# A change to a kernel

A Trainium2 kernel in Tile. Each change is traced through the code before it is run; then its result is given, and at the end why.

## The inputs

From the reference program:

~~~python
D_MODEL = 1024
BATCH = 1
SEQ = 512
DEPTH = 1
ATTN_GROUPS = ((128, 1), (512, 4), (2048, 16))
N_ATTN_GROUPS = len(ATTN_GROUPS)
HEADS_PER_GROUP = 6
ATTN_HEADS = N_ATTN_GROUPS * HEADS_PER_GROUP
HEAD_DIM = 64
ATTN_WIDTH = ATTN_HEADS * HEAD_DIM
ATTN_OUT_WIDTH = HEADS_PER_GROUP * HEAD_DIM
REL_BUCKETS = 32
REL_MAX_DISTANCE = 2048
POOL_WINDOWS = (2, 4, 8, 16)
POOL_WIDTH = D_MODEL
POOL_GROUP = POOL_WIDTH // len(POOL_WINDOWS)
SSD_INNER = D_MODEL
SSD_HEAD_DIM = 64
SSD_HEADS = SSD_INNER // SSD_HEAD_DIM
SSD_GROUPS = 2
SSD_STATE = 128
SSD_CONV = 4
SSD_CHUNK = 128
SSD_XBC = SSD_INNER + 2 * SSD_GROUPS * SSD_STATE
D_FF = 2816
FFN_CONV = 3
N_BRANCH = 3
NORM_EPS = 1e-6
IN_SPLIT_SIZES = (ATTN_WIDTH, ATTN_WIDTH, ATTN_WIDTH, POOL_WIDTH, SSD_INNER, SSD_XBC, SSD_HEADS, N_BRANCH * D_MODEL)
IN_WIDTH = sum(IN_SPLIT_SIZES)
kernel_name = "hybrid_gated_dilattn_pool_ssd_trunk"
~~~

The reference program's inputs, by name, type and shape:

~~~text
x: float32 [1, 512, 1024]
rel_bias: float32 [32, 18]
ln1_g: float32 [1, 1024]
w_in: float32 [1, 1024, 10128]
b_gate: float32 [1, 3072]
w_a: float32 [1, 384, 1024]
pool_w: float32 [1, 4, 256, 256]
pool_scale: float32 [1, 1024]
w_b: float32 [1, 1024, 1024]
ssd_conv_w: float32 [1, 4, 1536]
ssd_conv_b: float32 [1, 1536]
ssd_dt_bias: float32 [1, 16]
ssd_a_log: float32 [1, 16]
ssd_d: float32 [1, 16]
ssd_norm_w: float32 [1, 1024]
w_c: float32 [1, 1024, 1024]
w_o: float32 [1, 1024, 1024]
ln2_g: float32 [1, 1024]
ffn_w_up: float32 [1, 1024, 5632]
ffn_conv_w: float32 [1, 3, 5632]
ffn_conv_b: float32 [1, 5632]
ffn_w_down: float32 [1, 2816, 1024]
final_g: float32 [1024]
~~~

## The kernel

This version passes the check below.

~~~python
import math
from contextlib import ExitStack
import numpy as np
import concourse.bass as bass
import concourse.tile as tile
from concourse import mybir
from concourse._compat import with_exitstack
F32 = mybir.dt.float32
F32R = mybir.dt.float32r
AF = mybir.ActivationFunctionType
OP = mybir.AluOpType
AX = mybir.AxisListType
P = 128
S = 512
D = 1024
KD = D // P
EPS = 1e-6
HEADS = 6
DH = 64
AW = 1152
GROUPS = ((128, 1), (512, 4), (2048, 16))
BUCKETS = 32
MAXDIST = 2048
NEG = -1e30
SH = 16
DFF = 2816
KF = DFF // P
C_Q, C_K, C_V = 0, AW, 2 * AW
C_POOL = 3 * AW
C_Z = C_POOL + D
C_XBC = C_Z + D
C_DT = C_XBC + 1536
C_GATE = C_DT + SH
R_OFF = (0, 384, 640)
R_LEN = (384, 256, 256)
R_ALL = 896
STEPS = (1, 1, 4)
def _bucket(dist):
    half = BUCKETS // 2
    if dist < half:
        return dist
    large = half + int(math.log(dist / half) / math.log(MAXDIST / half) * (BUCKETS - half))
    return min(large, BUCKETS - 1)
def _constants():
    eye = np.eye(P, dtype=np.float32)
    tri = np.triu(np.ones((P, P), np.float32))
    hot = np.zeros((BUCKETS + 1, R_ALL), np.float32)
    for (window, dil), off, n, zero, step in zip(GROUPS, R_OFF, R_LEN, (255, 127, 127), STEPS):
        for j in range(n):
            rel = (zero - j) // step
            if (zero - j) % step == 0 and 0 <= rel <= window // dil:
                hot[_bucket(rel * dil), off + j] = 1.0
            else:
                hot[BUCKETS, off + j] = NEG
    ramp = np.ones((4, 16), np.float32)
    for g in range(4):
        w = 2 << g
        for t in range(w):
            ramp[g, t] = w / (t + 1.0)
    return {"c_eye": eye, "c_tri": tri, "c_hot": hot, "c_ramp": ramp}
class Job:
    def __init__(self, parts, k, c, body):
        self.parts, self.k, self.c, self.body = parts, k, c, body
        self.raw = self.split = None
        self.late = self.short = False
@with_exitstack
def trunk(ctx: ExitStack, tc, out, x, rel_bias, ln1_g, w_in, b_gate, w_a, pool_w, pool_scale, w_b,
          ssd_conv_w, ssd_conv_b, ssd_dt_bias, ssd_a_log, ssd_d, ssd_norm_w, w_c, w_o, ln2_g,
          ffn_w_up, ffn_conv_w, ffn_conv_b, ffn_w_down, final_g, c_eye, c_tri, c_hot, c_ramp):
    nc = tc.nc
    act, dve, pool, pe, sp = nc.scalar, nc.vector, nc.gpsimd, nc.tensor, nc.sync
    x, w_in, w_a, w_b, w_c, w_o = x[0], w_in[0], w_a[0], w_b[0], w_c[0], w_o[0]
    w_up, w_down = ffn_w_up[0], ffn_w_down[0]
    out = out[0]
    cpool = ctx.enter_context(tc.tile_pool(name="const", bufs=1))
    rows = ctx.enter_context(tc.tile_pool(name="rows", bufs=1))
    wraw = ctx.enter_context(tc.tile_pool(name="wraw", bufs=2))
    wspl = ctx.enter_context(tc.tile_pool(name="wspl", bufs=2))
    upool = ctx.enter_context(tc.tile_pool(name="upool", bufs=1))
    big = ctx.enter_context(tc.tile_pool(name="big", bufs=NBIG))
    alp = ctx.enter_context(tc.tile_pool(name="alp", bufs=6))
    ypool = ctx.enter_context(tc.tile_pool(name="ypool", bufs=2))
    tiny = ctx.enter_context(tc.tile_pool(name="tiny", bufs=8))
    psum = ctx.enter_context(tc.tile_pool(name="psum", bufs=4, space=bass.MemoryType.PSUM))
    dram = ctx.enter_context(tc.tile_pool(name="dram", bufs=1, space=bass.MemoryType.DRAM))
    if ORDERED:
        ctx.enter_context(tc.manual_schedule(engines=ORDERED))
    def T(name, dt=F32, shape=(P, S)):
        return big.tile(list(shape), dt, name=name, tag="t")
    def A(name):
        return alp.tile([P, S], F32, name=name, tag="al")
    def MM(name):
        return psum.tile([P, S], F32, name=name, tag="mm")
    def SM(name):
        return psum.tile([P, S], F32, name=name, tag="sm")
    def small(name, shape, dt=F32):
        return tiny.tile(list(shape), dt, name=name, tag="tiny")
    eye = cpool.tile([P, P], F32, name="eye")
    tri = cpool.tile([P, P], F32, name="tri")
    ones = cpool.tile([P, P], F32, name="ones")
    waiting, running = [], []
    second = []
    def flush():
        while second:
            second.pop(0)()
    def step():
        flush()
        for it in list(running):
            try:
                next(it)
            except StopIteration:
                running.remove(it)
        if waiting:
            it = waiting.pop(0)
            running.append(it)
            try:
                next(it)
            except StopIteration:
                running.remove(it)
    def after(n, it):
        for _ in range(n):
            yield
        yield from it
    def finish():
        while waiting or running:
            step()
    def fetch(job, cuts=1):
        raw = job.raw = wraw.tile([P, job.k, job.c], F32, name="raw", tag="raw")
        at = 0
        for src in job.parts:
            n = src.shape[-1] // cuts
            for i in range(cuts):
                sp.dma_start(raw[:, :, at:at + n], src[:, :, i * n:(i + 1) * n])
                at += n
    def split(job, cuts=1, later=False, eng=None, halves=False):
        k, c = job.k, job.c
        h = wspl.tile([P, k, c], F32R, name="wh", tag="wh")
        l = wspl.tile([P, k, c], F32R, name="wl", tag="wl")
        w = c // cuts
        job.split = h, l
        def high(i):
            o = slice(i * w, (i + 1) * w)
            act.copy(h[:, :, o], job.raw[:, :, o])
        def low(i):
            o = slice(i * w, (i + 1) * w)
            (eng or dve).tensor_tensor(l[:, :, o], job.raw[:, :, o], h[:, :, o].bitcast(F32),
                                       OP.subtract)
        def lows():
            for i in range(cuts):
                low(i)
                yield
        if halves:
            high(0)
            low(0)
            second.append(lambda: (high(1), low(1)))
            return
        for i in range(cuts):
            high(i)
        if later:
            return lows()
        for _ in lows():
            pass
    def wsrc(w, k0, k1, c0, c1):
        return w[k0 * P:k1 * P, c0:c1].rearrange("(k p) c -> p k c", p=P)
    def mm3(ps, wh, wl, xh, xl, ks, first=True, last=True, flip=False):
        n, total = 0, 3 * len(ks)
        for a, b in ((wh, xh), (wh, xl), (wl, xh)):
            for k in ks:
                l, r = (b(k), a(k)) if flip else (a(k), b(k))
                pe.matmul(ps, l, r, start=first and n == 0, stop=last and n == total - 1)
                n += 1
    def chunk_a(ps, ws, j, xh, xl, ks, lo=0, hi=S, k0=0):
        wh, wl = ws
        mm3(ps[:, lo:hi], lambda k: wh[:, k0 + k, j * P:(j + 1) * P],
            lambda k: wl[:, k0 + k, j * P:(j + 1) * P],
            lambda k: xh(k)[:, lo:hi], lambda k: xl(k)[:, lo:hi], ks)
    def jobs_a(w, c0, count, xh, xl, nk, evac, width=256):
        per = width // P
        for i in range(0, count, per):
            def body(ws, i=i):
                for j in range(per):
                    ps = MM("pa")
                    chunk_a(ps, ws, j, xh, xl, range(nk))
                    evac(i + j, ps)
                    if nk > 4 or j % 2:
                        step()
            yield Job([wsrc(w, 0, nk, c0 + i * P, c0 + i * P + width)], nk, width, body)
    def jobs_b(parts_of, c, xh, xl, nk, evac, kstep=4, mk=None, blocks=range(4), tail=0,
               turn_over=False):
        acc = {}
        starts = list(range(0, nk, kstep))
        held = []
        def use(k0, k1, ws, tb):
            wh, wl = ws
            mm3(acc[tb][:, :c], lambda k: wh[:, k - k0, :], lambda k: wl[:, k - k0, :],
                lambda k: xh(k, tb), lambda k: xl(k, tb), range(k0, k1),
                k0 == 0, k1 == nk, flip=True)
        for n, k0 in enumerate(starts):
            k1 = min(nk, k0 + kstep)
            def body(ws, n=n, k0=k0, k1=k1):
                if n == 0:
                    for tb in blocks:
                        acc[tb] = (mk or MM)("pb")
                late = n >= len(starts) - tail
                if late:
                    held.append((k0, k1, ws))
                if late and n < len(starts) - 1:
                    return
                for tb in blocks:
                    for a in (held if late else [(k0, k1, ws)]):
                        use(*a, tb)
                    if k1 == nk:
                        evac(tb, acc[tb])
                    if tb % 2:
                        step()
            job = Job(parts_of(k0, k1), k1 - k0, c, body)
            job.short = len(blocks) < 4
            if turn_over and n == len(starts) - 1:
                job.late = True
                def body(ws, job=job, inner=body):
                    late_split.append(job.prepare(later=True))
                    inner(ws)
                job.body = body
            yield job
    def rstd_of(ss, cols, n):
        sq, v, r, t, r2 = (small(nme, [P, cols]) for nme in ("sq", "v", "r", "rt", "r2"))
        dve.tensor_scalar(v, ss, 1.0 / n, EPS, OP.mult, OP.add)
        act.activation(sq, v, AF.Sqrt)
        dve.reciprocal(r, sq)
        if cols == 1:
            dve.scalar_tensor_tensor(t, r, v, r, OP.mult, OP.mult)
        else:
            dve.tensor_mul(t, r, r)
            dve.tensor_mul(t, t, v)
        dve.tensor_scalar(t, t, -0.5, 1.5, OP.mult, OP.add)
        dve.tensor_mul(r2, t, r)
        return r2
    def squares(eng, src, ss):
        junk = T("junk")
        if eng is act:
            act.activation(junk, src, AF.Square, accum_out=ss)
        else:
            dve.scalar_tensor_tensor(junk, src, 1.0, src, OP.mult, OP.mult, accum_out=ss)
    def grow(src):
        g = rows.tile([P, D], F32, name="grow", tag="grow")
        sp.dma_start(g, src.partition_broadcast(P))
        return g
    def norm_turn(us, uh, ul, tb):
        for h in range(2):
            ps = SM("uT")
            for j in range(4):
                pe.transpose(ps[:, j * P:(j + 1) * P], us[h][:, j * P:(j + 1) * P], eye)
            pv = ps.rearrange("p (j t) -> p j t", j=4)
            hh = uh[:, 4 * h:4 * h + 4, tb * P:(tb + 1) * P]
            act.copy(hh, pv)
            dve.tensor_sub(ul[:, 4 * h:4 * h + 4, tb * P:(tb + 1) * P], pv, hh.bitcast(F32))
    def norm_early(t, g):
        ss, v0, xg = small("ss", [P, 1]), cpool.tile([P, 1], F32, name=f"v0_{len(V0)}"), T("xg")
        squares(act, t, ss)
        dve.tensor_scalar(v0, ss, 1.0 / D, EPS, OP.mult, OP.add)
        pool.tensor_tensor(xg, t, g[:, :S], OP.mult)
        V0.append(v0)
        return v0, xg
    def norm_late(t, g, v0, outs):
        ss, v, sq, r, rt = (small(n, [P, 1]) for n in ("ss", "v", "sq", "r", "rt"))
        squares(act, t, ss)
        xg = T("xg")
        dve.tensor_tensor(xg, t, g[:, S:], OP.mult)
        dve.scalar_tensor_tensor(v, ss, 1.0 / D, v0, OP.mult, OP.add)
        act.activation(sq, v, AF.Sqrt)
        yield xg
        dve.reciprocal(r, sq)
        dve.scalar_tensor_tensor(rt, r, v, r, OP.mult, OP.mult)
        dve.tensor_scalar(rt, rt, -0.5, 1.5, OP.mult, OP.add)
        for o, src in outs(xg):
            dve.tensor_scalar(o, src, r, rt, OP.mult, OP.mult)
    V0 = []
    uh = upool.tile([P, KD, S], F32R, name="uh", tag="uh")
    ul = upool.tile([P, KD, S], F32R, name="ul", tag="ul")
    def uhk(k):
        return uh[:, k, :]
    def ulk(k):
        return ul[:, k, :]
    def columns(specs, name):
        total = sum(n for _, n in specs)
        r = T(name + "r")
        c = cpool.tile([P, total], F32, name=name)
        at, offs = 0, []
        for src, n in specs:
            sp.dma_start(r[at:at + n, :P], src)
            offs.append(at)
            at += n
        def turn():
            ps = SM(name + "p")
            pe.transpose(ps[:, :total], r[:total, :P], eye[:total, :total])
            dve.tensor_copy(c, ps[:, :total])
        return c, offs, turn
    bias = []
    def bias_rows():
        relb, hot = T("relb"), [T(f"hot{i}") for i in range(2)]
        dve.memset(relb[:, :18], 1.0)
        sp.dma_start(relb[:BUCKETS, :18], rel_bias)
        sp.dma_start(hot[0][:BUCKETS + 1, :S], c_hot[:, :S])
        sp.dma_start(hot[1][:BUCKETS + 1, :R_ALL - S], c_hot[:, S:])
        def part(tiles, lo, n):
            i = lo // S
            return tiles[i][:, lo - i * S:lo - i * S + n]
        def rows():
            rv = [T(f"rv{i}") for i in range(2)]
            rd = dram.tile([HEADS, R_ALL], F32, name="rdram")
            ps_r = [SM("psr0"), SM("psr1")]
            for g, (off, n) in enumerate(zip(R_OFF, R_LEN)):
                lo = off
                while lo < off + n:
                    m = min(off + n, (lo // S + 1) * S) - lo
                    pe.matmul(part(ps_r, lo, m)[:HEADS], relb[:BUCKETS + 1, 6 * g:6 * g + 6],
                              part(hot, lo, m)[:BUCKETS + 1], start=True, stop=True)
                    lo += m
            for i in range(2):
                m = (S, R_ALL - S)[i]
                dve.tensor_copy(rv[i][:HEADS, :m], ps_r[i][:HEADS, :m])
                sp.dma_start(rd[:, i * S:i * S + m], rv[i][:HEADS, :m])
            for i in range(6):
                b = T(f"b{i}")
                spans = ((0, 256, 0),) if i < 3 else ((1, P, 0), (2, P, 256))
                for g, width, at in spans:
                    src = bass.AP(tensor=rd.tensor, offset=rd.offset + R_OFF[g] + 2 * (i % 3) * R_ALL,
                                  ap=[[1, P], [R_ALL, 2], [1, width]])
                    sp.dma_start(b[:, at:at + 2 * width].rearrange("p (h c) -> p h c", h=2), src)
                bias.append(b)
            return
            yield
        return rows
    def bias_of(g, h):
        if g == 0:
            return bias[h // 2][:, (h % 2) * 256:(h % 2) * 256 + 256]
        o = 256 * (g - 1) + (h % 2) * P
        return bias[3 + h // 2][:, o:o + P]
    def perm(ap, g):
        return ap if g == 0 else ap.rearrange("p (j r) -> p r j", r=4)
    def grouped(ap, g):
        return ap.rearrange("p (r j) -> p r j", r=4)[:, :, ::-1]
    def blocked(ap, g):
        return ap.rearrange("p (r j) -> p r j", r=4) if g == 0 else perm(ap, g)
    def plain(ap, g):
        return ap if g == 0 else ap.rearrange("p (r j) -> p r j", r=4)
    dtr = cpool.tile([P, 4, SH], F32, name="dtr")
    V, QK, OT, NM, LS = {}, {}, {}, {}, {}
    def v_jobs(g):
        extra = SH if g == 0 else 0
        def parts(k0, k1):
            c = C_V + 384 * g
            r = [wsrc(w_in, k0, k1, c, c + 384)]
            if extra:
                r.append(wsrc(w_in, k0, k1, C_DT, C_DT + SH))
            return r
        def evac(tb, ps):
            t = T(f"v{g}")
            (act.copy if tb % 2 else dve.tensor_copy)(t[:, :384], ps[:, :384])
            if extra:
                dve.tensor_copy(dtr[:, tb, :], ps[:, 384:400])
            if g == 0:
                V[g, tb] = t
                return
            if tb == 0:
                for n in range(4):
                    V[g, n] = T(f"vr{g}")
            for n in range(4):
                sp.dma_start(V[g, n][32 * tb:32 * tb + 32, :384], t[n:P:4, :384])
        return jobs_b(parts, 384 + extra, lambda k, tb: uh[:, k, tb * P:(tb + 1) * P],
                      lambda k, tb: ul[:, k, tb * P:(tb + 1) * P], KD, evac)
    def qk_jobs(g):
        for i in range(3):
            def body(ws, i=i):
                for j, which in enumerate("qk"):
                    ps = MM("pqk")
                    chunk_a(ps, ws, j, uhk, ulk, range(KD))
                    t = T(f"{which}{g}")
                    if which == "q":
                        act.mul(grouped(t, g), blocked(ps, g), 0.125)
                    else:
                        dve.tensor_copy(plain(t, g), perm(ps, g))
                    QK[which, g, i] = t
                    step()
            cq, ck = C_Q + 384 * g + i * P, C_K + 384 * g + i * P
            yield Job([wsrc(w_in, 0, KD, cq, cq + P), wsrc(w_in, 0, KD, ck, ck + P)], KD, 256, body)
    def attend(g):
        nm = cpool.tile([P, 4, HEADS], F32, name=f"nm{g}")
        ls = cpool.tile([P, 4, HEADS], F32, name=f"ls{g}")
        if g == 0:
            banks = [[(1, 0, 2), (2, 1, 2)], [(3, 2, 2), (0, 0, 1)]]
        else:
            banks = [[(n, n, 1) for n in range(4)]]
        outs, probs, scores = {}, {}, {}
        def item(h, nb, bank):
            c, hh = h // 2, h % 2
            b = bias_of(g, h)
            off, spans = 0, []
            for n, kb, w in bank:
                spans.append((n, kb, w, off))
                off += w * P
            if hh == 0:
                q, k = QK["q", g, c], QK["k", g, c]
                pss = [SM("ps"), SM("ps")]
                for n, kb, w, o in spans:
                    for i in range(2):
                        r = slice(DH * i, DH * i + DH)
                        pe.matmul(pss[i][:, o:o + w * P], q[r, n * P:(n + 1) * P],
                                  k[r, kb * P:(kb + w) * P], start=True, stop=True)
                scores[c, nb] = pss
            ps = scores[c, nb][hh]
            total = off
            sb = T("sb")
            if g == 0 and total == 384:
                dve.tensor_tensor(sb[:, :256], ps[:, :256], b, OP.add)
                dve.tensor_tensor(sb[:, 256:384], ps[:, 256:384], b[:, P:], OP.add)
                for n, kb, w, off in spans:
                    dve.tensor_reduce(nm[:, n, h:h + 1], sb[:, off:off + w * P],
                                      AX.X, OP.max, negate=True)
            else:
                n = len(bank)
                dve.tensor_tensor(sb.rearrange("p (n c) -> p n c", n=n),
                                  ps.rearrange("p (n c) -> p n c", n=n),
                                  b.unsqueeze(1).to_broadcast([P, n, S // n]), OP.add)
                n0 = bank[0][0]
                dve.tensor_reduce(nm[:, n0:n0 + n, h], sb.rearrange("p (n c) -> p n c", n=n),
                                  AX.X, OP.max, negate=True)
            for n, kb, w, off in spans:
                act.activation(sb[:, off:off + w * P], sb[:, off:off + w * P], AF.Exp,
                               bias=nm[:, n, h:h + 1], accum_out=ls[:, n, h:h + 1])
            yield
            yield
            pt = SM("pt")
            for o in range(0, total, P):
                pe.transpose(pt[:, o:o + P], sb[:, o:o + P], eye)
            (act.copy if h % 2 else dve.tensor_copy)(sb[:, :total], pt[:, :total])
            probs[h, nb] = sb
            if h % 2 == 0:
                return
            yield
            if c not in outs:
                outs[c] = SM("po")
            po = outs[c]
            for n, kb, w, off in spans:
                for i in range(w):
                    for hh in range(2):
                        pe.matmul(po[DH * hh:DH * hh + DH, n * P:(n + 1) * P],
                                  V[g, kb + i][:, (2 * c + hh) * DH:(2 * c + hh + 1) * DH],
                                  probs[2 * c + hh, nb][:, off + i * P:off + (i + 1) * P],
                                  start=i == 0, stop=i == w - 1)
            if nb == len(banks) - 1:
                o = T(f"o{g}")
                act.copy(blocked(o, g), grouped(po, g))
                OT[g, c] = o
        def stats():
            for src, store, nme in ((nm, NM, "nmT"), (ls, LS, "lsT")):
                ps = SM("pst")
                for n in range(4):
                    pe.transpose(ps[:HEADS, n * P:(n + 1) * P], src[:, n, :], eye)
                t = T(nme)
                dve.tensor_copy(blocked(t[:HEADS], g), grouped(ps[:HEADS], g))
                store[g] = t
            return
            yield
        for c in range(3):
            for nb, bank in enumerate(banks):
                for hh in range(2):
                    waiting.append(item(2 * c + hh, nb, bank))
        waiting.append(after(2, stats()))
    AO = []
    def combine():
        mm, den, tmp = T("mmin"), T("den"), T("dtmp")
        yield
        dve.tensor_tensor(mm[:HEADS], NM[0][:HEADS], NM[1][:HEADS], OP.min)
        dve.tensor_tensor(mm[:HEADS], mm[:HEADS], NM[2][:HEADS], OP.min)
        for g in range(3):
            n = NM[g][:HEADS]
            dve.tensor_tensor(n, mm[:HEADS], n, OP.subtract)
            act.activation(n, n, AF.Exp)
        yield
        for g in range(3):
            n, l = NM[g][:HEADS], LS[g][:HEADS]
            dve.tensor_tensor(tmp[:HEADS] if g else den[:HEADS], n, l, OP.mult)
            if g:
                dve.tensor_tensor(den[:HEADS], den[:HEADS], tmp[:HEADS], OP.add)
        yield
        dve.reciprocal(tmp[:HEADS], den[:HEADS])
        wd = dram.tile([3, HEADS, S], F32, name="wd")
        for g in range(3):
            n = NM[g][:HEADS]
            pool.tensor_tensor(n, n, tmp[:HEADS], OP.mult)
            sp.dma_start(wd[g], n)
        yield
        for c in range(3):
            for g in range(3):
                wb = T("wb")
                for hh in range(2):
                    sp.dma_start(wb[DH * hh:DH * hh + DH, :],
                                 wd[g, 2 * c + hh, :].partition_broadcast(DH))
                pool.tensor_tensor(OT[g, c], OT[g, c], wb, OP.mult)
                if (3 * c + g) % 2:
                    yield
    def split_o(c):
        for g in (1, 2):
            dve.tensor_tensor(OT[0, c], OT[0, c], OT[g, c], OP.add)
        ah, al = T("ah", F32R), T("al", F32R)
        act.copy(ah, OT[0, c])
        AO.append((ah, al))
        yield
        dve.tensor_sub(al, OT[0, c], ah.bitcast(F32))
    ramp = cpool.tile([P, 4, 16], F32, name="ramp")
    DP, YB = {}, {}
    def pool_evac(m, ps):
        g = m // 2
        w = 2 << g
        u = T("pu")
        act.copy(u, ps)
        cur, sh = u, 1
        while sh < w:
            nxt = T("psw")
            pool.tensor_tensor(nxt[:, sh:], cur[:, sh:], cur[:, :S - sh], OP.add)
            pool.tensor_copy(nxt[:, :sh], cur[:, :sh])
            cur, sh = nxt, sh * 2
        pool.tensor_tensor(cur[:, :w], cur[:, :w], ramp[:, g, :w], OP.mult)
        def later():
            yield
            d = T("pd")
            dve.scalar_tensor_tensor(d, cur, 1.0 / w, u, OP.mult, OP.subtract)
            dh, dl = T("pdh", F32R), T("pdl", F32R)
            act.copy(dh, d)
            dve.tensor_sub(dl, d, dh.bitcast(F32))
            DP[m] = (dh, dl)
        running.append(later())
    def pool_out_job():
        def body(ws):
            for m in range(8):
                g, j = m // 2, m % 2
                ps = MM("ppw")
                chunk_a(ps, ws, j, lambda k: DP[2 * g + k][0], lambda k: DP[2 * g + k][1], range(2),
                        k0=2 * g)
                yh, yl = T("ybh", F32R), T("ybl", F32R)
                sc = col[:, o_ps + m:o_ps + m + 1]
                act.mul(yh, ps, sc)
                dve.scalar_tensor_tensor(yl, ps, sc, yh.bitcast(F32), OP.mult, OP.subtract)
                YB[m] = (yh, yl)
                if m % 4 == 3:
                    step()
        yield Job([pool_w[0].rearrange("g (k p) d -> p (g k) d", p=P)], 8, 256, body)
    XS, YT, Y = {}, {}, {}
    def xbc_evac(m, ps):
        if m < 8:
            if m % 4 == 0:
                Y[m // 4] = ypool.tile([P, 4, S], F32, name="xs", tag="xs")
            t = Y[m // 4][:, m % 4, :]
        else:
            t = T("xcv")
        act.activation(t, ps, AF.Identity, bias=col[:, o_cb + m:o_cb + m + 1],
                       scale=col[:, o_cw + 36 + m:o_cw + 36 + m + 1])
        for k in range(3):
            sh = 3 - k
            dve.scalar_tensor_tensor(t[:, sh:], ps[:, :S - sh],
                                     col[:, o_cw + 12 * k + m:o_cw + 12 * k + m + 1],
                                     t[:, sh:], OP.mult, OP.add)
        XS[m] = t
    n16 = 4 * SH
    cst = {}
    def ssd_prep():
        f = lambda nme: cst.setdefault(nme, cpool.tile([P, n16], F32, name=nme))
        b16 = cpool.tile([P, 2, SH], F32, name="b16")
        for i, src in enumerate((ssd_dt_bias, ssd_a_log)):
            sp.dma_start(b16[:, i, :], src[0].partition_broadcast(P))
        dr, gr = T("dr"), T("gr")
        sp.dma_start(dr[:8, S - 2:], ssd_d[0].rearrange("(c h) -> c h", h=2))
        sp.dma_start(gr[:8, :P], ssd_norm_w[0].rearrange("(c p) -> c p", p=P))
        yield
        dve.tensor_copy(dr[:8, :P].rearrange("p (h d) -> p h d", h=2),
                        dr[:8, S - 2:].unsqueeze(2).to_broadcast([8, 2, DH]))
        dgc = cst["dgc"] = cpool.tile([P, 16], F32, name="dgc")
        v4 = lambda t: t.rearrange("p (a b) -> p a b", a=4)
        bc = lambda i: b16[:, i, :].unsqueeze(1).to_broadcast([P, 4, SH])
        xx, t, u, s, zz, dtv, a = (f(nme) for nme in ("dtx", "dtt", "dtu", "dts", "dtz", "dtv", "dta"))
        dve.tensor_tensor(v4(xx), dtr, bc(0), OP.add)
        dve.scalar_tensor_tensor(t, xx, -1.0, xx, OP.mult, OP.max)
        act.activation(t, t, AF.Exp, scale=-1.0)
        act.activation(b16[:, 1, :], b16[:, 1, :], AF.Exp)
        yield
        dve.tensor_scalar(u, t, 2.0, None, OP.add)
        dve.reciprocal(u, u)
        dve.tensor_mul(s, t, u)
        dve.tensor_mul(zz, s, s)
        dve.tensor_scalar(u, zz, 2.0 / 17, 2.0 / 15, OP.mult, OP.add)
        for d in (13, 11, 9, 7, 5, 3, 1):
            dve.tensor_mul(u, u, zz)
            dve.tensor_scalar(u, u, 2.0 / d, None, OP.add)
        dve.tensor_mul(u, u, s)
        dve.scalar_tensor_tensor(dtv, xx, 0.0, u, OP.max, OP.add)
        dve.scalar_tensor_tensor(v4(a), v4(dtv), -1.0, bc(1), OP.mult, OP.mult)
        yield
        yield
        ps = SM("pcs")
        pe.matmul(ps[:, :n16], tri, a, start=True, stop=True)
        pe.matmul(ps[:, n16:2 * n16], ones, a, start=True, stop=True)
        for i, r in enumerate((dr, gr)):
            pe.transpose(ps[:, 2 * n16 + 8 * i:2 * n16 + 8 * i + 8], r[:8, :P], eye[:8, :8])
        dve.tensor_copy(dgc, ps[:, 2 * n16:2 * n16 + 16])
        acs, tot, dec = (f(nme) for nme in ("acs", "tot", "dec"))
        dve.tensor_copy(acs, ps[:, :n16])
        dve.tensor_copy(tot, ps[:, n16:2 * n16])
        dve.tensor_tensor(dec, tot, acs, OP.subtract)
        act.activation(dec, dec, AF.Exp)
        act.activation(tot, tot, AF.Exp)
        yield
        pt = SM("pact")
        for c in range(4):
            pe.transpose(pt[:SH, c * P:(c + 1) * P], acs[:, c * SH:(c + 1) * SH], eye)
        at, et = T("acst"), T("east")
        dve.tensor_copy(at[:SH], pt[:SH])
        ad = cst["ad"] = dram.tile([SH, S], F32, name="ad")
        sp.dma_start(ad, at[:SH])
        act.activation(et[:SH], pt[:SH], AF.Exp)
        ed = cst["ed"] = dram.tile([SH, S], F32, name="ed")
        sp.dma_start(ed, et[:SH])
    def hb(t, c, h0, n=8):
        return t[:, c * SH + h0:c * SH + h0 + n].unsqueeze(2).to_broadcast([P, n, DH])
    def h3(t):
        return t.rearrange("p (h d) -> p h d", h=8)
    btok, prev, done = {}, {}, set()
    def btok_item(gi):
        ps = SM("pbt")
        for c in range(4):
            pe.transpose(ps[:, c * P:(c + 1) * P], XS[8 + gi][:, c * P:(c + 1) * P], eye)
        t = btok[gi] = T("btok")
        act.copy(t, ps)
        return
        yield
    def ssd_item(c, gi):
        cs = slice(c * P, (c + 1) * P)
        dtv, acs, dec, tot, ad, ed = (cst[n] for n in ("dtv", "acs", "dec", "tot", "ad", "ed"))
        als = []
        for q in range(2):
            al = A("al")
            h0 = 8 * gi + 4 * q
            sp.dma_start(al.rearrange("p (h l) -> p h l", h=4), ad[h0:h0 + 4, cs].partition_broadcast(P))
            als.append(al)
        if c:
            ea = T("ea")
            for i in range(2):
                h0 = 8 * gi + i
                sp.dma_start(ea[DH * i:DH * i + DH].rearrange("p (j l) -> p j l", j=4),
                             ed[h0:h0 + 8 - i:2, cs].partition_broadcast(DH))
        ps = SM("pxs")
        for j in range(4):
            pe.transpose(ps[:, j * P:(j + 1) * P], XS[4 * gi + j][:, cs], eye)
        xc = T("xc")
        dve.tensor_tensor(h3(xc), h3(ps), hb(dtv, c, 8 * gi), OP.mult)
        y = Y[gi][:, :, cs]
        pcb = SM("pcb")
        pe.matmul(pcb[:, :P], XS[8 + gi][:, cs], XS[10 + gi][:, cs], start=True, stop=True)
        cbt = T("cbt", F32, (P, P))
        dve.tensor_tensor(cbt, pcb[:, :P], tri, OP.mult)
        if c < 3:
            xd = T("xd")
            pool.tensor_tensor(h3(xd), h3(xc), hb(dec, c, 8 * gi), OP.mult)
        yield
        for q in range(2):
            a3 = als[q].rearrange("p (h l) -> p h l", h=4)
            for j in range(4):
                i = c * SH + 8 * gi + 4 * q + j
                dve.tensor_scalar(a3[:, j, :], a3[:, j, :], acs[:, i:i + 1], 0.0, OP.subtract, OP.min)
            act.activation(als[q], als[q], AF.Exp)
        yield
        for q in range(2):
            a3 = als[q].rearrange("p (h l) -> p h l", h=4)
            dve.tensor_tensor(a3, a3, cbt.unsqueeze(1).to_broadcast([P, 4, P]), OP.mult)
        yield
        if c and c < 3:
            nw = T("st")
            pool.tensor_tensor(h3(nw), h3(prev[gi]), hb(tot, c, 8 * gi), OP.mult)
        yield
        py = SM("py")
        for j in range(4):
            for i in range(2):
                o, lo = (2 * j + i) * DH, (2 * j + i) % 4 * P
                pe.matmul(py[DH * i:DH * i + DH, j * P:(j + 1) * P], xc[:, o:o + DH],
                          als[j // 2][:, lo:lo + P], start=True, stop=True)
        by_j = lambda t: t.rearrange("p (j l) -> p j l", j=4)
        if c:
            po = SM("pyo")
            for j in range(4):
                pe.matmul(po[:, j * P:(j + 1) * P], prev[gi][:, j * P:(j + 1) * P], XS[10 + gi][:, cs],
                          start=True, stop=True)
            dve.tensor_tensor(ea, po, ea, OP.mult)
            dve.tensor_tensor(ea, ea, py, OP.add)
        for j in range(4):
            m = 4 * gi + j
            dve.scalar_tensor_tensor(y[:, j, :], y[:, j, :], cst["dgc"][:, m:m + 1],
                                     by_j(ea if c else py)[:, j, :], OP.mult, OP.add)
        done.add((c, gi))
        if c < 3:
            pst = SM("pst")
            pe.matmul(pst, btok[gi][:, cs], xd, start=True, stop=True)
            if c == 0:
                nw = T("st")
                act.copy(nw, pst)
            else:
                dve.tensor_tensor(nw, nw, pst, OP.add)
            prev[gi] = nw
    def ssd_start():
        for m in (8, 9, 0, 1, 2, 3, 10, 4, 5, 6, 7, 11):
            act.activation(XS[m], XS[m], AF.Silu)
        for gi in range(2):
            waiting.append(btok_item(gi))
        for c, gi, gap in SSD_ORDER:
            waiting.append(ssd_item(c, gi))
            for _ in range(gap):
                waiting.append(iter(()))
        for c in range(3):
            waiting.append(split_o(c))
    SQ = {0: [], 1: []}
    def z_jobs(gi):
        def evac(j, ps):
            t = T("zs")
            act.activation(t, ps, AF.Silu)
            running.append(gated(gi, j, t))
        return jobs_a(w_in, C_Z + S * gi, 4, uhk, ulk, KD, evac)
    def gated(gi, j, z):
        yield
        while (3, gi) not in done:
            yield
        y = Y[gi][:, j, :]
        dve.tensor_tensor(y, y, z, OP.mult)
        sq = T("sq")
        act.activation(sq, y, AF.Square)
        yield
        SQ[gi].append(sq)
        if len(SQ[gi]) > 1:
            (dve if len(SQ[gi]) == 4 else pool).tensor_tensor(SQ[gi][0], SQ[gi][0], sq, OP.add)
    def y_norm(gi):
        while len(SQ[gi]) < 4:
            yield
        yield
        ps = SM("pss")
        for tb in range(4):
            pe.matmul(ps[:, tb:tb + 1], SQ[gi][0][:, tb * P:(tb + 1) * P], ones[:, :1],
                      start=True, stop=True)
        r = rstd_of(ps[:, :4], 4, S)
        dg = T("dg")
        dve.tensor_tensor(dg.rearrange("p (b t) -> p b t", b=4), eye.unsqueeze(1).to_broadcast([P, 4, P]),
                          r.unsqueeze(2).to_broadcast([P, 4, P]), OP.mult)
        yield
        ps = SM("prb")
        pe.matmul(ps, ones, dg, start=True, stop=True)
        for j in range(4):
            y, m = Y[gi][:, j, :], 4 * gi + j
            dve.scalar_tensor_tensor(y, y, cst["dgc"][:, 8 + m:9 + m], ps, OP.mult, OP.mult)
            yh, yl = T("yth", F32R), T("ytl", F32R)
            act.copy(yh, y)
            YT[m] = (yh, yl)
            if j % 2:
                yield
                for q in (m - 1, m):
                    dve.tensor_sub(YT[q][1], Y[gi][:, q % 4, :], YT[q][0].bitcast(F32))
    MG, MH, SG = {}, {}, {}
    def gate_jobs(b, lo=0, hi=8):
        def evac(m, ps):
            s = SG[b, lo + m] = T("sg")
            o = o_bg + 8 * b + lo + m
            act.activation(s, ps, AF.Sigmoid, bias=col[:, o:o + 1])
        return jobs_a(w_in, C_GATE + b * D + lo * P, hi - lo, uhk, ulk, KD, evac)
    def branch_jobs(b, w, parts, nk, last=False):
        def evac(m, ps):
            s = SG[b, m]
            dve.tensor_tensor(s, s, ps, OP.mult)
            if m not in MG:
                MG[m] = s
                return
            (dve if last else pool).tensor_tensor(MG[m], MG[m], s, OP.add)
            if last:
                h, l = T("mgh", F32R), T("mgl", F32R)
                act.copy(h, MG[m])
                dve.tensor_sub(l, MG[m], h.bitcast(F32))
                MH[m] = (h, l)
        return jobs_a(w, 0, 8, lambda k: parts[k][0], lambda k: parts[k][1], nk, evac,
                      width=256 if nk > 4 else 512)
    X1 = {}
    nxt = {}
    late, late_split = [], []
    def load_x1():
        nxt["g2"] = grow(ln2_g[0])
        for tb in range(4):
            for h in range(2):
                t = X1[tb, h] = T("x1")
                sp.dma_start(t, x[tb * P:(tb + 1) * P, h * S:(h + 1) * S])
    def wo_jobs(pair, h):
        def evac(tb, ps):
            t = X1[tb, h]
            dve.tensor_tensor(t, t, ps, OP.add)
            if h == 0:
                nxt[tb] = norm_early(t, nxt["g2"])
                return
            if "uh" not in nxt:
                nxt["uh"] = upool.tile([P, KD, S], F32R, name="uh2", tag="uh")
                nxt["ul"] = upool.tile([P, KD, S], F32R, name="ul2", tag="ul")
            v0, xg0 = nxt[tb]
            us = [T("u0"), T("u1")]
            it = norm_late(t, nxt["g2"], v0, lambda xg1: ((us[0], xg0), (us[1], xg1)))
            next(it)
            def rest():
                next(it, None)
                yield
                norm_turn(us, nxt["uh"], nxt["ul"], tb)
            if pair == 0:
                r = rest()
                next(r)
                running.append(after(1, r))
            elif tb == 2:
                r2 = rest()
                next(r2)
                late.append(r2)
            else:
                late.append(rest())
                late_split.pop(0)()
        return jobs_b(lambda k0, k1: [wsrc(w_o, k0, k1, h * S, h * S + S)], S,
                      lambda k, tb: MH[k][0][:, tb * P:(tb + 1) * P],
                      lambda k, tb: MH[k][1][:, tb * P:(tb + 1) * P], KD, evac,
                      blocks=(2 * pair, 2 * pair + 1), turn_over=pair == 1 and h == 1)
    ACTS = {}
    wide = []
    ff = {}
    def ff_cols():
        ff["c0"], (ff["w0"],), t0 = columns([
            (ffn_conv_w[0].rearrange("k (c p) -> (k c) p", p=P)[0:128], 128)], "fcol0")
        ff["c1"], (ff["w1"], ff["b"]), t1 = columns([
            (ffn_conv_w[0].rearrange("k (c p) -> (k c) p", p=P)[128:132], 4),
            (ffn_conv_b[0].rearrange("(c p) -> c p", p=P), 44)], "fcol1")
        def turn():
            yield
            yield
            t0()
            t1()
        running.append(turn())
    def fw(k, m):
        i = 44 * k + m
        return ff["c0"][:, i:i + 1] if i < 128 else ff["c1"][:, i - 128:i - 127]
    HC = {}
    def up_evac(m, ps):
        t = HC[m] = T("hc")
        act.activation(t, ps, AF.Identity, bias=ff["c1"][:, ff["b"] + m:ff["b"] + m + 1], scale=fw(2, m))
        for k in range(2):
            sh = 2 - k
            dve.scalar_tensor_tensor(t[:, sh:], ps[:, :S - sh], fw(k, m), t[:, sh:], OP.mult, OP.add)
        if m < KF:
            act.activation(t, t, AF.Silu)
            return
        a = HC[m - KF]
        pool.tensor_tensor(a, a, t, OP.mult)
        def later():
            yield
            k = m - KF
            if k == 0:
                wide.extend(ypool.tile([P, 4, S], F32R, name=n, tag="xs") for n in ("fh", "fl"))
            h, l = (t[:, k, :] for t in wide) if k < 4 else (T("fh", F32R), T("fl", F32R))
            act.copy(h, a)
            dve.tensor_sub(l, a, h.bitcast(F32))
            ACTS[k] = (h, l)
        running.append(later())
    def up_jobs():
        held = []
        def opening(job, half):
            def body(ws):
                uh2, ul2 = nxt["uh"], nxt["ul"]
                low = job.prepare(later=True) if half == 0 else None
                if half == 0:
                    next(late[1])
                pss = [MM("pu") for _ in range(2)]
                def product(a, b, i):
                    for j in range(2):
                        for k in range(KD):
                            pe.matmul(pss[j][:, :256], a[:, k, j * P:(j + 1) * P], b[:, k, :256],
                                      start=i + k == 0, stop=i == 2 and k == KD - 1)
                product(ws[0], uh2, 0)
                product(ws[0], ul2, 1)
                next(late.pop(0), None)
                if low:
                    low()
                product(ws[1], uh2, 2)
                for j in range(2):
                    held.append((ws, j, pss[j], KF * half + j))
                if half == 0:
                    return
                for n, (ws_, j, ps, m) in enumerate(held):
                    chunk_a(ps, ws_, j, lambda k: uh2[:, k, :], lambda k: ul2[:, k, :], range(KD), 256, S)
                    if n == 1:
                        job.prepare()
                    up_evac(m, ps)
                    step()
            return body
        for p in range(KF // 2):
            for half in range(2):
                def body(ws, p=p, half=half):
                    uh2, ul2 = nxt["uh"], nxt["ul"]
                    for j in range(2):
                        ps = MM("pu")
                        chunk_a(ps, ws, j, lambda k: uh2[:, k, :], lambda k: ul2[:, k, :], range(KD))
                        up_evac(KF * half + 2 * p + j, ps)
                        step()
                c = half * DFF + p * 256
                job = Job([wsrc(w_up, 0, KD, c, c + 256)], KD, 256, body)
                if p == 0:
                    job.late = True
                    job.body = opening(job, half)
                yield job
    fin = {}
    def down_jobs(h):
        def evac(tb, ps):
            t = X1[tb, h]
            dve.tensor_tensor(t, t, ps, OP.add)
            if h == 0:
                fin[tb] = norm_early(t, fin["g"])
                return
            v0, xg0 = fin[tb]
            for _ in norm_late(t, fin["g"], v0, lambda xg1: ((xg1, xg1), (xg0, xg0))):
                xg1 = _
            for i, o in ((1, xg1), (0, xg0)):
                sp.dma_start(out[tb * P:(tb + 1) * P, i * S:(i + 1) * S], o)
        return jobs_b(lambda k0, k1: [wsrc(w_down, k0, k1, h * S, h * S + S)], S,
                      lambda k, tb: ACTS[k][0][:, tb * P:(tb + 1) * P],
                      lambda k, tb: ACTS[k][1][:, tb * P:(tb + 1) * P], KF, evac,
                      mk=(MM, SM)[h], tail=2 if h else 0)
    class Call:
        def __init__(self, fn):
            self.fn = fn
    def program():
        yield from jobs_a(w_in, C_POOL, 8, uhk, ulk, KD, pool_evac)
        yield Call(lambda: waiting.append(rows_of_bias()))
        yield from gate_jobs(1)
        yield from pool_out_job()
        yield from branch_jobs(1, w_b, YB, 8)
        for g in range(3):
            yield from v_jobs(g)
            yield from qk_jobs(g)
            yield Call(lambda g=g: attend(g))
            if g == 0:
                yield Call(lambda: waiting.insert(5, ssd_prep()))
        yield Call(lambda: waiting.append(combine()))
        yield from jobs_a(w_in, C_XBC, 12, uhk, ulk, KD, xbc_evac)
        for i, job in enumerate(gate_jobs(0)):
            if i == 0:
                job.body = lambda ws, inner=job.body: (ssd_start(), inner(ws))
            yield job
        many = {"a": branch_jobs(0, w_a, AO, 3), "g": gate_jobs(2),
                "Z": z_jobs(0), "z": z_jobs(1)}
        for token in MIX:
            if token in many:
                yield next(many[token])
            else:
                yield Call(lambda i=int(token): waiting.append(y_norm(i)))
        yield Call(finish)
        yield from branch_jobs(2, w_c, YT, 8, last=True)
        yield Call(load_x1)
        for pair in range(2):
            for h in range(2):
                yield from wo_jobs(pair, h)
            if pair == 0:
                yield Call(ff_cols)
        yield from up_jobs()
        yield Call(lambda: fin.setdefault("g", grow(final_g)))
        yield Call(finish)
        yield from down_jobs(0)
        yield from down_jobs(1)
    jobs = list(program())
    weights = [j for j in jobs if isinstance(j, Job)]
    xin, warm = {}, small("warm", [P, 1])
    dve.memset(ones, 1.0)
    dve.memset(warm, 1.0)
    act.activation(warm, warm, AF.Sqrt)
    first = [MM("pa") for _ in range(4)]
    def warm_up(n):
        for i in range(n):
            pe.matmul(first[3][:, :P], ones, ones, start=True, stop=True)
    def load_x(tb):
        for h in range(2):
            t = xin[tb, h] = T("xin")
            sp.dma_start(t, x[tb * P:(tb + 1) * P, h * S:(h + 1) * S])
    load_x(0)
    g8, g1 = T("g8"), cpool.tile([P, KD], F32, name="g1")
    sp.dma_start(g8[:KD, :P], ln1_g[0].rearrange("(k p) -> k p", p=P))
    sp.dma_start(eye, c_eye)
    load_x(1)
    fetch(weights[0], 2)
    fetch(weights[1])
    load_x(2)
    load_x(3)
    sp.dma_start(ramp, c_ramp.partition_broadcast(P))
    col, (o_cw, o_cb, o_bg, o_ps), turn = columns([
        (ssd_conv_w[0].rearrange("k (c p) -> (k c) p", p=P), 48),
        (ssd_conv_b[0].rearrange("(c p) -> c p", p=P), 12),
        (b_gate[0].rearrange("(c p) -> c p", p=P), 24),
        (pool_scale[0].rearrange("(c p) -> c p", p=P), 8)], "col")
    sp.dma_start(tri, c_tri)
    rows_of_bias = bias_rows()
    def row_squares(tb, ss, n=1, eng=dve):
        for i in range(n):
            squares(act, xin[tb + i, 0], ss[:, i:i + 1])
            squares(eng, xin[tb + i, 1], ss[:, n + i:n + i + 1])
        dve.tensor_tensor(ss[:, :n], ss[:, :n], ss[:, n:2 * n], OP.add)
        return ss[:, :n]
    def x_block(tb, k):
        return xin[tb, k // 4][:, (k % 4) * P:(k % 4 + 1) * P]
    def turned(k, lo, ps):
        hh = uh[:, k, lo:lo + 256]
        act.mul(hh, ps, g1[:, k:k + 1])
        dve.scalar_tensor_tensor(ul[:, k, lo:lo + 256], ps, g1[:, k:k + 1], hh.bitcast(F32),
                                 OP.mult, OP.subtract)
    def begin(n, lo, hi, between=lambda early: None):
        wh, wl = weights[n].split
        order = [(wh, uh, 0)]
        for k in range(1, KD):
            order += [(wh, uh, k), (wh, ul, k - 1)]
        order.append((wh, ul, KD - 1))
        for part in (order, [(wl, uh, k) for k in range(KD)]):
            for a, b, k in part:
                for j in range(2):
                    pe.matmul(first[2 * n + j][:, lo:hi], a[:, k, j * P:(j + 1) * P], b[:, k, lo:hi],
                              start=a is wh and b is uh and k == 0, stop=a is wl and k == KD - 1)
            between(part is order)
        if hi == S:
            for j in range(2):
                pool_evac(2 * n + j, first[2 * n + j])
                step()
    warm_up(WARM)
    diag = [T("diag") for _ in range(2)]
    banks = [SM("uT") for _ in range(4)]
    def bank(k):
        return banks[k % 4][:, (k // 4) * 256:(k // 4) * 256 + 256]
    def turn_scale(tb, k):
        pe.matmul(bank(k)[:, tb * P:(tb + 1) * P], x_block(tb, k), diag[tb][:, :P], start=True, stop=True)
    for tb in range(2):
        r = rstd_of(row_squares(tb, small("ss", [P, 2]), eng=(dve, act)[tb]), 1, D)
        dve.tensor_scalar(diag[tb][:, :P], eye, r, None, OP.mult)
        if tb == 0:
            for k in range(KD):
                turn_scale(0, k)
    pe.transpose(first[2][:, :KD], g8[:KD, :P], eye[:KD, :KD])
    dve.tensor_copy(g1, first[2][:, :KD])
    split(weights[0], 2, eng=pool)
    for k in range(KD):
        turn_scale(1, k % 2 * 4 + k // 2)
    for k in range(KD):
        turned(k, 0, bank(k))
    low = split(weights[1], 2, later=True)
    ss = row_squares(2, small("ss", [P, 4]), 2)
    next(low)
    r = rstd_of(ss, 2, D)
    for tb in (2, 3):
        for h in range(2):
            t = xin[tb, h]
            if h:
                dve.tensor_scalar(t, t, r[:, tb - 2:tb - 1], None, OP.mult)
            else:
                act.mul(t, t, r[:, tb - 2:tb - 1])
    next(low)
    begin(0, 0, 256)
    def turns(early):
        if not early:
            return
        for k in range(4):
            banks[k] = SM("uT")
        for k in range(KD):
            for tb in range(2):
                pe.transpose(bank(k)[:, tb * P:(tb + 1) * P], x_block(2 + tb, k), eye)
        for k in range(KD):
            turned(k, 256, bank(k))
    begin(1, 0, 256, turns)
    turn()
    fetch(weights[2])
    fetch(weights[3])
    begin(0, 256, S)
    split(weights[2])
    begin(1, 256, S)
    n = 0
    for job in jobs:
        if not isinstance(job, Job):
            job.fn()
            continue
        flush()
        if n >= 2:
            def prepare(n=n, later=False):
                low = None
                if n + 1 < len(weights) and weights[n + 1].split is None:
                    if later or weights[n].short or not HALVES[0] <= n < HALVES[1]:
                        low = split(weights[n + 1], later=True)
                    else:
                        split(weights[n + 1], 2, halves=True)
                def rest():
                    for _ in low or ():
                        pass
                    for m in (n + 2, n + 3):
                        if m < len(weights) and weights[m].raw is None:
                            fetch(weights[m])
                if later:
                    return rest
                rest()
            if job.late:
                job.prepare = prepare
            else:
                prepare()
            job.body(job.split)
        n += 1
    finish()
from concourse.engine_type import EngineType
ORDERED = {EngineType.PE, EngineType.Activation, EngineType.DVE, EngineType.Pool}
NBIG = 52
HALVES = 0, 34
MIX = "gggZZ0zzg1aa"
SSD_ORDER = ((0, 0, 1), (1, 0, 1), (0, 1, 1), (2, 0, 1), (1, 1, 1), (3, 0, 1), (2, 1, 1), (3, 1, 1))
WARM = 12
_INS = ['x', 'rel_bias', 'ln1_g', 'w_in', 'b_gate', 'w_a', 'pool_w', 'pool_scale', 'w_b',
        'ssd_conv_w', 'ssd_conv_b', 'ssd_dt_bias', 'ssd_a_log', 'ssd_d', 'ssd_norm_w', 'w_c',
        'w_o', 'ln2_g', 'ffn_w_up', 'ffn_conv_w', 'ffn_conv_b', 'ffn_w_down', 'final_g']
def kernel(**inputs):
    import concourse.bacc as _bacc
    from concourse.bass_utils import run_bass_kernel_spmd as _run
    nc = _bacc.Bacc("TRN2", target_bir_lowering=False, num_devices=1, dynamic_dma_scratch_size=1024)
    arrays, args = {}, {}
    def put(name, a):
        a = np.ascontiguousarray(a)
        arrays[f"in_{name}_dram"] = a
        args[name] = nc.dram_tensor(f"in_{name}_dram", a.shape, mybir.dt.from_np(a.dtype),
                                    kind="ExternalInput").ap()
    for name in _INS:
        put(name, inputs[name])
    for name, a in _constants().items():
        put(name, a)
    o = nc.dram_tensor("out_0_dram", (1, S, D), F32, kind="ExternalOutput").ap()
    with tile.TileContext(nc) as tc:
        trunk(tc, o, **args)
    r = _run(nc, [arrays], core_ids=[0])
    return r.results[0]["out_0_dram"]
~~~

## The check

Each version is built for the chip and then run in the instruction-level simulator with its race detector on. The run must end, and the outputs must be finite and agree with the reference within bounds. A version can fail by a data race, a semaphore race, a deadlock, NaN or inf, wrong values, a read of memory that it has not written, or a refusal by the build. The simulator fills memory that was never written with NaN and refuses most reads of bytes that still belong to an earlier tile. Tile gives a tile its slot at its first write; tiles of one tag take their slots in the order in which the code first writes them, while other ready work may be reordered; a deadlock over slots is found when the kernel is built.

## Change 1, to the kernel above

~~~diff
--- before.py
+++ after.py
@@ -99,6 +99,14 @@
     tri = cpool.tile([P, P], F32, name="tri")
     ones = cpool.tile([P, P], F32, name="ones")
     waiting, running = [], []
+    FREE = ()
+    def fill(items):
+        for it in items:
+            at = next((i for i, w in enumerate(waiting) if w is FREE), None)
+            if at is None:
+                waiting.append(it)
+            else:
+                waiting[at] = it
     second = []
     def flush():
         while second:
@@ -111,7 +119,7 @@
             except StopIteration:
                 running.remove(it)
         if waiting:
-            it = waiting.pop(0)
+            it = iter(waiting.pop(0))
             running.append(it)
             try:
                 next(it)
@@ -462,11 +470,8 @@
                 store[g] = t
             return
             yield
-        for c in range(3):
-            for nb, bank in enumerate(banks):
-                for hh in range(2):
-                    waiting.append(item(2 * c + hh, nb, bank))
-        waiting.append(after(2, stats()))
+        fill([item(2 * c + hh, nb, bank) for c in range(3) for nb, bank in enumerate(banks)
+              for hh in range(2)] + [after(2, stats())])
     AO = []
     def combine():
         mm, den, tmp = T("mmin"), T("den"), T("dtmp")
@@ -498,8 +503,8 @@
                     sp.dma_start(wb[DH * hh:DH * hh + DH, :],
                                  wd[g, 2 * c + hh, :].partition_broadcast(DH))
                 pool.tensor_tensor(OT[g, c], OT[g, c], wb, OP.mult)
-                if (3 * c + g) % 2:
-                    yield
+            yield
+            running.append(after(1, split_o(c)))
     def split_o(c):
         for g in (1, 2):
             dve.tensor_tensor(OT[0, c], OT[0, c], OT[g, c], OP.add)
@@ -713,9 +718,7 @@
         for c, gi, gap in SSD_ORDER:
             waiting.append(ssd_item(c, gi))
             for _ in range(gap):
-                waiting.append(iter(()))
-        for c in range(3):
-            waiting.append(split_o(c))
+                waiting.append(FREE)
     SQ = {0: [], 1: []}
     def z_jobs(gi):
         def evac(j, ps):
@@ -942,12 +945,11 @@
             yield Call(lambda g=g: attend(g))
             if g == 0:
                 yield Call(lambda: waiting.insert(5, ssd_prep()))
-        yield Call(lambda: waiting.append(combine()))
-        yield from jobs_a(w_in, C_XBC, 12, uhk, ulk, KD, xbc_evac)
-        for i, job in enumerate(gate_jobs(0)):
-            if i == 0:
-                job.body = lambda ws, inner=job.body: (ssd_start(), inner(ws))
-            yield job
+            if g == 1:
+                yield from jobs_a(w_in, C_XBC, 12, uhk, ulk, KD, xbc_evac)
+                yield Call(ssd_start)
+        yield Call(lambda: fill([after(2, combine())]))
+        yield from gate_jobs(0)
         many = {"a": branch_jobs(0, w_a, AO, 3), "g": gate_jobs(2),
                 "Z": z_jobs(0), "z": z_jobs(1)}
         for token in MIX:
@@ -1112,7 +1114,7 @@
 ORDERED = {EngineType.PE, EngineType.Activation, EngineType.DVE, EngineType.Pool}
 NBIG = 52
 HALVES = 0, 34
-MIX = "gggZZ0zzg1aa"
+MIX = "ZZ0zz1ggggaa"
 SSD_ORDER = ((0, 0, 1), (1, 0, 1), (0, 1, 1), (2, 0, 1), (1, 1, 1), (3, 0, 1), (2, 1, 1), (3, 1, 1))
 WARM = 12
 _INS = ['x', 'rel_bias', 'ln1_g', 'w_in', 'b_gate', 'w_a', 'pool_w', 'pool_scale', 'w_b',
~~~

### Trace

1. The hunks in order.
 - `FREE = ()` and `fill` place items into empty places of the Python list `waiting`.
 - `step` wraps the popped object in `iter(...)`.
 - `attend` passes its items and `stats()` through `fill`.
 - `combine` yields once per `c` and appends `after(1, split_o(c))` to `running`.
 - `ssd_start` leaves `FREE` as its gaps and no longer queues `split_o`.
 - `program` moves the XBC jobs and `ssd_start` between groups 1 and 2, and delays `combine` by `after(2, ...)`.
 - `MIX` becomes "ZZ0zz1ggggaa".
 - Touched: tag "t" (52 slots), "al" (6), "sm" (4 banks), and the program order of producers and consumers. No shape or operand changes.

2. Python mechanics. `iter(())` raises StopIteration at the first `next`, which `step` catches. `iter` of a generator is that generator. `w is FREE` matches only the one empty tuple. `for it in list(running)` walks a copy, so an item that `running.append` adds during it first runs in the next step.

3. Steps per job. `jobs_b` has `if tb % 2: step()` for every job of `v_jobs`, so `v_jobs` gives 2 jobs × 2 = 4 steps. `qk_jobs` gives 6, so a group gives 10. XBC gives 12. After `attend(0)`, `waiting` holds 13 items, plus `ssd_prep` = 14. Group 1 pops 10 and leaves it9, it10, it11 and stats0. `attend(1)` adds 7, making 11. XBC's 12 steps empty the list.

4. Is `cst` full before `ssd_item` reads it? `ssd_prep` is popped as the 6th of group 1's steps and has five yields, so it ends at about the first XBC step. `ssd_start` runs after all 12 XBC evacuations, so every `XS[m]` exists, and `dtr` came from `v_jobs(0)`. This closes.

5. `ssd_start` queues btok0, btok1 and 8 × (item, FREE) = 18 entries. Group 2 pops 10: btok0, btok1, s00, F, s10, F, s01, F, s20, F. Eight remain: s11,F,s30,F,s21,F,s31,F. `attend(2)` has 7 entries; four fill the gaps and three go behind. The list is s11,it0,s30,it1,s21,it2,s31,it3,it4,it5,stats2, then `after(2, combine())`. Call the next step number 1; entry n is popped at step n.

6. Does `combine` read `NM[2]` and `OT[2, 2]` early? stats2 is popped at 11 and its body runs at 13. it5 is popped at 10 and writes `OT` at 13. `combine` is popped at 12, starts at 14, does its minima at 15 and multiplies c=0 at 18. Group 1's stats ended during `v_jobs(2)`. All are written first.

7. Is `AO` complete before the "a" jobs? The multiplies fall at 18, 19 and 20, and the appends of `split_o` at 19, 20 and 21. For c=2, `after(1, ...)` yields at 22, `AO.append` runs at 23, and `dve.tensor_sub(al, ...)` at 24. Steps before the first "a" body: `gate_jobs(0)` 8, ZZ 4, zz 4, gggg 8, which is 24. The step follows the last gate's `evac`, so `al` of c=2 is written just before the first `chunk_a` of `branch_jobs(0, ...)` names it. The margin is zero steps but the order holds. The order of `AO` is 0, 1, 2.

8. SSD recurrences. Items remain two steps apart: s20 at -1, s11 at 1, s30 at 3, s21 at 5, s31 at 7. Each ends four steps after its pop. s21 reads `prev[1]` at 8, after s11 ended at 5; s31 reads it at 11, after s21 ended at 9. For "al", a step runs `running` before it pops, so an item's two tiles have their last read in `py` before the item four steps later takes two. At most 4 older and new tiles are live together, within 6.

9. `gated` and `y_norm`. `done` holds (3,0) at 7 and (3,1) at 11. z tiles for group 0 appear at 9–12, and `y_norm(0)` sees four squares at 14. `y_norm(1)` sees them at 18 and writes its last `ytl` at 22. `Call(finish)` precedes the `w_c` branch in any case.

10. PSUM "sm". Could a score bank held across an SSD item exhaust four slots? `pss[1]` stays live from it0 (step 2) to it1 (step 4). Between them an SSD step needs at most `py` and `pyo` together, making 3. `pxs`, `pcb`, `pst` and `pt` are read in the step that writes them. `prb` is held over steps 16–17 and again over steps 20–21, when no other "sm" tile is taken. No point needs a fifth bank.

11. Tag "t", live tiles in program order against 52.
 - Step 2, at it0's `sb`: MG 8, SG 2, OT 6, NM/LS 4, V 4, bias 3, QK 4, XS 4, btok 2, prev 2, new state 1, s20 3, s11 4, sb 1 = 48.
 - Step 3, at s30: MG 8, SG 3, OT 6, NM/LS 4, V 4, bias 3, QK 4, XS 4, btok 1, prev 2, sb 1, s11 3, s30 3 = 46.
 - Step 8: MG 8, SG 8, OT 7, NM/LS 4, V 4, bias 2, QK 2, XS 1, btok 1, prev 1, state 1, s21 3, s31 3, sb 2 = 47.

12. The later peak. Step 22: MG 8, SG[0] 8, SG[2] 6, YT 16, OT at most 7, AO 3 = 48. Step 24: 8 + 8 + 8 + 16, AO 6, OT 1 = 47. Before that, at step 20: MG 8, SG 12, OT 9, YT 10, one `wb` and `dg`, about 41. No allocation in these counts passes 52, so no tile waits for a release that its own engine issues later.

13. Weights. The job order changes, so the indices that `HALVES` covers hold their jobs in another order. Widths 256, 384 and 400 halve evenly, and `flush()` runs before each body, so the second half of `wh`/`wl` is issued before its use. `wraw` and `wspl` rotate as the job list does.

14. New operands: none. `split_o` and `combine` keep their instructions. Their cross-engine order (Pool product, DVE add, ScalarE copy, TensorE read) goes through tracked tiles, so moved accesses keep their semaphores.

15. Weighing. The riskiest access is the "a" branch's read of `al` for c=2, closed by `dve.tensor_sub(al, OT[0, c], ah.bitcast(F32))` in step 24 of 24. Second is slot pressure, with 48 of 52 at it0's `sb` in step 2. A miscount there would show as a slot deadlock at build. The forecast is a pass.

Verdict before the run: it passes the check (chance of passing: 85 in 100).

### Result

The version passed the check.

## Why change 1 passed

A near version read memory that it had not written, or went out of bounds:

~~~text
RuntimeError: Attempt to read data for sbuf tensor al_4735 (id: 518) accessed memory that's potentially conflicting with
  - wb_4659 (line 89, id: 509)
~~~

From that version to this one:

~~~diff
--- before.py
+++ after.py
@@ -504,6 +504,5 @@
                                  wd[g, 2 * c + hh, :].partition_broadcast(DH))
                 pool.tensor_tensor(OT[g, c], OT[g, c], wb, OP.mult)
-                if (3 * c + g) % 2:
-                    yield
+            yield
             running.append(after(1, split_o(c)))
     def split_o(c):
~~~

The tightest place is `al` for c=2, which the first "a" body reads. Counting steps from the end of `qk_jobs(2)`, `gate_jobs(0)` and `ZZ0zz1gggg` give 8 + 4 + 4 + 8 = 24 steps before that body. `combine` is popped at 12, starts at 14 and multiplies at 18, 19 and 20. With one `yield` per `c`, `split_o(2)` is appended at 21, waits at 22, appends to `AO` at 23, and at 24 issues `dve.tensor_sub(al, OT[0, c], ah.bitcast(F32))`.

The near version yields under `if (3 * c + g) % 2:`, which is true four times (1, 3, 5, 7). There `split_o(2)` is appended at 22, enters `AO` at 24 and would write `al` at 25, after the first `chunk_a` has named it. `AO` already has three entries, so Python raises nothing. The message shows a read of an `al` tile in memory conflicting with a `wb` tile. It does not name c, but only c=2 is late: `al` for c=0 and c=1 is written at 22 and 24.

The deciding rule comes from the code and the message: the write must stand before the read in the order the code issues them. The simulator's pass does not settle the chip (not run).

The trace in hindsight. The forecast was right. Step 7 decided it: it found 24 steps before the "a" body and the write at step 24, "The margin is zero steps but the order holds." The near version lies exactly one step beyond that margin. The counts in steps 3 to 9 recompute, and the tile sums 48, 46, 47, 48 and 47 add up. Steps 11 and 12 sample only some steps, so their conclusion about tag "t" was argued from samples; the pass settles that this build finds no slot deadlock. No step rests on left-out lines.

To carry over. When generator-driven work is moved or its yields change, count the steps until its last write against the steps before the first job that reads it; a list entry such as `AO` may exist one step before its second tile is written.
